# A change to a kernel

A Trainium2 kernel in Tile for eight cores. Each change is traced through the code before it is run; then its result is given, and at the end why.

## The inputs

From the reference program:

~~~python
D_MODEL = 2048
BATCH = 1
SEQ = 256
DEPTH = 1
N_META = 16
HEAD_DIM = 128
FOX_HEADS = 8
SB_HEADS = 8
FOX_WIDTH = FOX_HEADS * HEAD_DIM
SB_WIDTH = SB_HEADS * HEAD_DIM
D_FF = 5632
Q_BLOCK = 128
RMS_EPS = 1e-6
FFN_RESIDUAL_WEIGHT = 0.5
FORGET_BIAS_INIT = 3.0
IN_SIZES = [FOX_WIDTH, FOX_WIDTH, FOX_WIDTH, FOX_HEADS,
            SB_WIDTH, SB_WIDTH, SB_WIDTH,
            D_MODEL, D_MODEL]
IN_PROJ_WIDTH = sum(IN_SIZES)
IN_SPLIT_POINTS = [int(v) for v in np.cumsum(IN_SIZES)[:-1]]
kernel_name = "hybrid_fox_stickbreak_macaron"
_drawn_inputs = setup_float32
def setup_float32(seed: int = 0) -> dict:
    key = jax.random.key(0)
    ks = jax.random.split(key, 20)
    f32 = jnp.float32
    nrm = lambda k, shape, fan_in: jax.random.normal(k, shape, f32) * (fan_in ** -0.5)
    gain = lambda k, shape: 1.0 + 0.02 * jax.random.normal(k, shape, f32)
    return {
        "x": jax.random.normal(ks[0], (BATCH, SEQ, D_MODEL), f32),
        "meta_tokens": jax.random.normal(ks[1], (N_META, D_MODEL), f32),
        "ffn1_norm": gain(ks[2], (DEPTH, D_MODEL)),
        "ffn1_w_gate": nrm(ks[3], (DEPTH, D_MODEL, D_FF), D_MODEL),
        "ffn1_w_up": nrm(ks[4], (DEPTH, D_MODEL, D_FF), D_MODEL),
        "ffn1_w_down": nrm(ks[5], (DEPTH, D_FF, D_MODEL), D_FF),
        "mix_norm": gain(ks[6], (DEPTH, D_MODEL)),
        "w_in": nrm(ks[7], (DEPTH, D_MODEL, IN_PROJ_WIDTH), D_MODEL),
        "b_forget": FORGET_BIAS_INIT + 0.1 * jax.random.normal(ks[8], (DEPTH, FOX_HEADS), f32),
        "fox_q_norm": gain(ks[9], (DEPTH, FOX_HEADS, HEAD_DIM)),
        "fox_k_norm": gain(ks[10], (DEPTH, FOX_HEADS, HEAD_DIM)),
        "w_branch_fox": nrm(ks[11], (DEPTH, FOX_WIDTH, D_MODEL), FOX_WIDTH),
        "w_branch_sb": nrm(ks[12], (DEPTH, SB_WIDTH, D_MODEL), SB_WIDTH),
        "w_out": nrm(ks[13], (DEPTH, D_MODEL, D_MODEL), D_MODEL),
        "ffn2_norm": gain(ks[14], (DEPTH, D_MODEL)),
        "ffn2_w_gate": nrm(ks[15], (DEPTH, D_MODEL, D_FF), D_MODEL),
        "ffn2_w_up": nrm(ks[16], (DEPTH, D_MODEL, D_FF), D_MODEL),
        "ffn2_w_down": nrm(ks[17], (DEPTH, D_FF, D_MODEL), D_FF),
    }
def setup_float32(seed=0):
    import zlib
    import numpy as np
    out = dict(_drawn_inputs(seed))
    spreads = {}
    factors = {'ffn1_norm': 6.221,
     'mix_norm': 5.869,
     'b_forget': 19.374,
     'fox_q_norm': 8.0,
     'fox_k_norm': 8.0,
     'ffn2_norm': 7.493}
    for name, (base, spread) in spreads.items():
        noise = np.random.default_rng([zlib.crc32(name.encode()), seed]).standard_normal(out[name].shape)
        drawn = base * np.exp(spread * noise) if base else spread * noise
        out[name] = __import__('jax').numpy.asarray(drawn.astype(out[name].dtype))
    for name, factor in factors.items():
        out[name] = (out[name] * factor).astype(out[name].dtype)
    return out
def setup_inputs():
    return {k: jnp.asarray(v).astype(jnp.bfloat16) for k, v in setup_float32(0).items()}
~~~

## The kernel

This version passes the check below. Parts that the changes do not touch are left out, as marked.

~~~python
# ... lines 1 to 3 stand in the diff
BF = mybir.dt.bfloat16
F32 = mybir.dt.float32
I32 = mybir.dt.int32
ACT = mybir.ActivationFunctionType
OP = mybir.AluOpType
AX = mybir.AxisListType
ALL = ("core_a", "core_b", "hbm")
EPS = 1e-6
L = 272
NEG = -1.0e30
SCALE = 128 ** -0.5
def input_shard_spec():
    d2 = (None, None, ALL)
    d1 = (None, ALL)
    return {
# ... lines 19 to 31 stand in the diff
            shared[name] = sp.tile(shape, BF, name=name)
            return shared[name]
        ha = sh("ha", [128, 8, 2 * L])
        hb = sh("hb", [128, 8, 2 * L])
        hc = sh("hc", [128, 8, L])
        hd = sh("hd", [128, 4, L])
        hA = sh("hA", [128, 8, L])
        hB = sh("hB", [128, 8, L])
        oA = sh("oA", [128, 8, 256])
        oB = sh("oB", [128, 8, 256])
        xg = sh("xg", [128, 16, L])
        pr1 = sp.tile([128, 8, 3], F32, name="pr1")
        pr2 = sp.tile([128, 8, 2], F32, name="pr2")
# ... lines 45 to 52 stand in the diff
    def t(shape, dt, name, tag=None, bufs=None):
        kw = {}
        if tag:
            kw["tag"] = tag
        if bufs:
            kw["bufs"] = bufs
        return sp.tile(shape, dt, name=name, **kw)
    cnt = [0]
    def bank(dt=F32):
        cnt[0] += 1
        return pp.tile([128, 512 if dt == F32 else 1024], dt, name=f"pb{cnt[0]}", tag="bank")
    loads = []
    def load(dst, src, depth=4):
        i = nc.sync.dma_start(out=dst, in_=src)
        if len(loads) >= depth:
            tc.add_manual_dep(i.ins, loads[-depth].ins.name,
                              mybir.DependencyInfo(mybir.DependencyClass.Sync, mybir.DependencyReason.DATA),
                              reason="bound the loads in flight")
        loads.append(i)
        return i
    def bcast(dst, src, pat, sizes=None):
        s = sems.pop(0)
        kw = {"sizes": sizes} if sizes else {}
        inc = cc.remote_dma_broadcast_einops(dst, src, remote_sem=s, repeat=pat, **kw)
        return lambda: cc.wait_inc(s, inc, acquire=[dst])
    x = ins["x"]
    xv = x[0, :, :].rearrange("(t p) f -> p t f", p=128)
    xt = t([128, 2, 2048], BF, "xt", "x8")
    xm = t([32, 2048], BF, "xm", "w4")
    nc.sync.dma_start(out=xm[0:16, :], in_=ins["meta_tokens"][:, :])
# ... lines 83 to 89 stand in the diff
        w1.append([w[:, k, :, :] for k in range(4)])
    w1 = [k for c in w1 for k in c]
    ident = t([128, 128], BF, "ident")
# ... lines 93 to 100 stand in the diff
    V.memset(onesf[:], 1.0)
    V.memset(onesb[:], 1.0)
    G.memset(mfox[:], 0.0)
    G.affine_select(out=mfox[:], in_=mfox[:], compare_op=OP.is_ge, fill=NEG, base=0, pattern=[[-1, 128]], channel_multiplier=1)
    G.memset(msb[:], 0.0)
    G.affine_select(out=msb[:], in_=msb[:], compare_op=OP.is_gt, fill=NEG, base=0, pattern=[[-1, 128]], channel_multiplier=1)
    def gu1_load(p):
        w1 = []
        for c in range(2):
            w = t([128, 8, 2, 256], BF, f"{p}w1{c}", f"wqk{c}")
            for h in range(2):
                for s, nm in enumerate((f"{p}_w_gate", f"{p}_w_up")):
                    r0 = c * 1024 + h * 512
                    load(w[:, 4 * h:4 * h + 4, s, :], ins[nm][0, r0:r0 + 512, 0:256].rearrange("(k p) n -> p k n", p=128))
            w1 += [w[:, k, :, :] for k in range(8)]
        return w1
    def gu2_load(p, between=lambda: None):
        w2 = []
        for c in range(4):
            w = t([128, 4, 960], BF, f"{p}w2{c}", f"w2{c}")
            for h in range(2):
                for s, nm in enumerate((f"{p}_w_gate", f"{p}_w_up")):
                    r0 = c * 512 + h * 256
                    load(w[:, 2 * h:2 * h + 2, s * 512:s * 512 + 448], ins[nm][0, r0:r0 + 256, 256:704].rearrange("(k p) n -> p k n", p=128))
            w2.append(w)
            if c == 0:
                between()
        return w2
# ... lines 129 to 134 stand in the diff
            G.dma_start(out=d[r * 16:(r + 1) * 16, :, :], in_=wr[r, 640:704, :].rearrange("(c p) n -> p c n", p=16))
    def down_load(p):
        w = ins[f"{p}_w_down"][0, :, :].rearrange("(r q) n -> q r n", q=704)
        tiles = []
        for j in range(5):
            d = t([128, 8, 256], BF, f"{p}wd{j}", f"wd{j}")
            for h in range(2):
                load(d[:, 4 * h:4 * h + 4, :], w[j * 128:(j + 1) * 128, 4 * h:4 * h + 4, :])
            tiles.append(d)
        d = t([128, 4, 256], BF, f"{p}wdr", "wdr")
        tiles.append(d)
        return tiles
# ... lines 147 to 164 stand in the diff
        P.transpose(pm[:, 18 * k:18 * k + 17], xm[0:17, k * 128:(k + 1) * 128], ident[0:17, 0:17])
    pmv = pm[:, 0:288].rearrange("p (k c) -> p k c", c=18)
    S1 = t([128, 4], F32, "S1")
    V.memset(S1[:], 1.0)
    A.activation(oB[0:16, :, :].rearrange("p r f -> p (r f)"), xm[0:16, :], ACT.Square, accum_out=S1[0:16, 2:3])
    g1 = t([128, 16], F32, "g1")
    V.tensor_copy(g1[:], pmv[:, :, 16])
    V.tensor_tensor(xg[:, :, 0:16], pmv[:, :, 0:16], g1[:].rearrange("p (k a) -> p k a", a=1).broadcast_to([128, 16, 16]), op=OP.mult)
    S1c = t([128, 2, 4], F32, "S1c")
    junk = oA[:].rearrange("p r f -> p (r f)")
    def xpose(q):
        px = [bank(BF), bank(BF)]
        for k in range(4):
            for tt in range(2):
                P.transpose(px[k % 2][:, k // 2 * 256 + tt * 128:k // 2 * 256 + tt * 128 + 128], xt[:, tt, (q * 4 + k) * 128:(q * 4 + k + 1) * 128], ident[:])
        for k in range(4):
            kk = q * 4 + k
            src = px[k % 2][:, k // 2 * 256:k // 2 * 256 + 256]
            if k % 2 == 0:
                V.tensor_scalar(xg[:, kk, 16:L], src, g1[:, kk:kk + 1], None, op0=OP.mult)
            else:
                A.activation(xg[:, kk, 16:L], src, ACT.Copy, scale=g1[:, kk:kk + 1])
    def xsquare(q):
        for tt in range(2):
            A.activation(junk[:, 0:512], xt[:, tt, q * 512:(q + 1) * 512], ACT.Square, accum_out=S1c[:, tt, q:q + 1])
    def rsqrt(dst, src, n, name, pre=None):
        xe = t([128, n], F32, name + "xe", "nrxe%d" % n)
        ti = t([128, n], I32, name + "ti", "nrti%d" % n)
        t1 = t([128, n], F32, name + "t1", "nrt1%d" % n)
        if pre is not None:
            V.tensor_scalar(xe[:], src, pre, EPS, op0=OP.mult, op1=OP.add)
            src = xe[:]
        V.tensor_scalar(ti[:], src.bitcast(I32), 1, None, op0=OP.logical_shift_right)
        V.tensor_scalar(dst.bitcast(I32), ti[:], -1.0, float(0x5F3759DF), op0=OP.mult, op1=OP.add)
        for _ in range(2):
            V.tensor_tensor(t1[:], dst, dst, op=OP.mult)
            V.scalar_tensor_tensor(t1[:], t1[:], -0.5, src, op0=OP.mult, op1=OP.mult)
            V.scalar_tensor_tensor(dst, t1[:], 1.5, dst, op0=OP.add, op1=OP.mult)
        return src
    def diags(r, cols, name):
        out = []
        for i, (c, off, n) in enumerate(cols):
            d = t([128, 128], F32, f"{name}d{i}", f"diag{i}")
            V.tensor_scalar(d[:, 0:n], identf[:, 0:n], r[:, c:c + 1], None, op0=OP.mult)
            out.append((d, off, n))
        return out
    def spread(ds, name, width, places=None):
        ps = None if places else bank()
        rb = t([128, width], F32, name, "rb", bufs=2)
        for i, (d, off, n) in enumerate(ds):
            dst = places[i][:, 0:n] if places else ps[:, off:off + n]
            P.matmul(dst, lhsT=onesf[:], rhs=d[:, 0:n], start=True, stop=True)
            if places:
                A.copy(rb[:, off:off + n], dst)
        if not places:
            A.copy(rb[:], ps[:, 0:width])
        return rb
    own = [t([128, 2, L], BF, "own0"), t([128, 2, L], BF, "own1"), t([128, L], BF, "own2"), t([64, L], BF, "own3")]
    def glu(dst, pg, pu, rbg, rbu, np_, n, name):
        tg = t([128, L], F32, name + "tg", "tg", bufs=2)
        vu = t([128, L], F32, name + "vu", "vu", bufs=2)
        V.tensor_tensor(tg[0:np_, 0:n], pg, rbg, op=OP.mult)
        A.activation(tg[0:np_, 0:n], tg[0:np_, 0:n], ACT.Silu)
        V.tensor_tensor(vu[0:np_, 0:n], pu, rbu, op=OP.mult)
        V.tensor_tensor(dst, tg[0:np_, 0:n], vu[0:np_, 0:n], op=OP.mult)
    def ffn_gu(p, w1, w2, wd, pass1, rhs, n, get_rb):
        b1 = [bank() for _ in range(4)]
        def step1(k, off, wd, ap):
            for j in range(2):
                for s in range(2):
                    P.matmul(b1[2 * j + s][:, off:off + wd], lhsT=w1[k][:, s, j * 128:(j + 1) * 128], rhs=ap, start=k == 0, stop=k == 15)
        pass1(step1)
        b2 = [bank() for _ in range(4)]
        rb = None
        for k in range(16):
            for j in range(2):
                for s in range(2):
                    P.matmul(b2[2 * j + s][:, 0:n], lhsT=w2[k // 4][:, k % 4, s * 512 + j * 128:s * 512 + (j + 1) * 128], rhs=rhs(k), start=k == 0, stop=k == 15)
            if k == 5:
                rb = get_rb([b[:, 272:512] for b in b1])
                for j in range(2):
                    glu(own[0][:, j, 0:n], b1[2 * j][:, 0:n], b1[2 * j + 1][:, 0:n], rb[:, 0:n], rb[:, 0:n], 128, n, f"{p}a{j}")
        w_a = bcast(ha[:, :, 0:2 * n].rearrange("p r (j f) -> p r j f", j=2), own[0][:, :, 0:n], "R p j f -> S p R j f")
        rest_load(p, wd[5])
        pair_up(w2)
        for j in range(2):
            glu(own[1][:, j, 0:n], b2[2 * j][:, 0:n], b2[2 * j + 1][:, 0:n], rb[:, 0:n], rb[:, 0:n], 128, n, f"{p}b{j}")
        w_b = bcast(hb[:, :, 0:2 * n].rearrange("p r (j f) -> p r j f", j=2), own[1][:, :, 0:n], "R p j f -> S p R j f")
        w_a()
        b3 = [bank() for _ in range(3)]
        for k in range(16):
            P.matmul(b3[2][:, 0:n], lhsT=w2[k // 4][:, k % 4, 384:512], rhs=rhs(k), start=k == 0, stop=k == 15)
        glu(own[3][:, 0:n], b3[2][0:64, 0:n], b3[2][64:128, 0:n], rb[0:64, 0:n], rb[64:128, 0:n], 64, n, f"{p}d")
        w_d = bcast(hd[:, :, 0:n], own[3][:, 0:n], "R (c p) f -> S (R p) c f", {"p": 16})
        for i in range(2):
            for k in range(16):
                P.matmul(b3[i][:, 0:n], lhsT=w2[k // 4][:, k % 4, 256 + 512 * i:384 + 512 * i], rhs=rhs(k), start=k == 0, stop=k == 15)
        w_b()
        glu(own[2][:, 0:n], b3[0][:, 0:n], b3[1][:, 0:n], rb[:, 0:n], rb[:, 0:n], 128, n, f"{p}c")
        w_c = bcast(hc[:, :, 0:n], own[2][:, 0:n], "R p f -> S p R f")
        w_d()
        w_c()
    def hid_tiles(n):
        out = []
        for h, base in ((ha, 0), (hb, 2)):
            for j in range(2):
                for r in range(8):
                    out.append((base + j, r, h[:, r, j * n:(j + 1) * n]))
        for c in range(4):
            out.append((5, c, hd[:, c, 0:n]))
        for r in range(8):
            out.append((4, r, hc[:, r, 0:n]))
        return out
    r1 = t([128, 4], F32, "r1")
    d1 = []
    def ffn1_pass1(step):
# ... lines 281 to 283 left out
        for q in range(4):
            for k in range(4):
                step(q * 4 + k, 0, L, xg[:, q * 4 + k, :])
            if q < 2:
                xpose(q + 2)
                xsquare(q + 1)
        xsquare(3)
        V.tensor_reduce(S1[:, 0:2], S1c[:], axis=AX.X, op=OP.add)
        rsqrt(r1[:, 0:3], S1[:, 0:3], 3, "n1", pre=1.0 / 2048)
# ... lines 293 to 304 stand in the diff
        for tt in range(2):
            P.transpose(pr[:, m * 272 + 16 + tt * 128:m * 272 + 144 + tt * 128], xo[:, tt, m * 128:(m + 1) * 128], ident[:])
    xres = t([128, 2, L], F32, "xres", "xres")
    xresg = t([128, 2, L], F32, "xresg", "hg")
# ... lines 309 to 321 stand in the diff
                load(wgt[m][i][:, 4 * h:4 * h + 4, :], wi[:, m, 4 * h:4 * h + 4, bass.ds(pid * 256 + o, 256)])
    wbr = [t([128, 8, 256], BF, f"wbr{i}", ("w4", "w4b")[i]) for i in range(2)]
    for i, nm in enumerate(("w_branch_fox", "w_branch_sb")):
        v = ins[nm][0, :, :].rearrange("(r p) n -> p r n", p=128)
        for h in range(2):
            load(wbr[i][:, 4 * h:4 * h + 4, :], v[:, 4 * h:4 * h + 4, :])
    wo = t([128, 16, 256], BF, "wo", "x8")
    for h in range(4):
        load(wo[:, 4 * h:4 * h + 4, :], ins["w_out"][0, h * 512:(h + 1) * 512, :].rearrange("(k p) n -> p k n", p=128))
# ... lines 331 to 333 left out
    h1res = t([128, 2, L], F32, "h1res")
    sqh = t([128, 2, L], BF, "sqh", "sqh")
    HT = hid_tiles(L)
    w_h = []
    pds = [bank(), bank()]
    def down1(m, lo, hi):
        for i in range(lo, hi):
            wt, r, ap = HT[i]
            P.matmul(pds[m][:, 0:L], lhsT=wd1[wt][:, r, m * 128:(m + 1) * 128], rhs=ap, start=i == 0, stop=i == 43)
# ... lines 343 to 345 left out
    for m in range(2):
        pd = pds[m]
        if m == 1:
            down1(1, 20, 44)
        V.scalar_tensor_tensor(hs[:, m, :], pd[:, 0:L], gq[:, m:m + 1], xresg[:, m, :], op0=OP.mult, op1=OP.add)
        w_h.append(bcast((hA, hB)[m][:], hs[:, m, :], "R p f -> S p R f"))
        V.scalar_tensor_tensor(h1res[:, m, :], pd[:, 0:L], 0.5, xres[:, m, :], op0=OP.mult, op1=OP.add)
        A.activation(sqh[:, m, :], h1res[:, m, :], ACT.Square)
        if m == 1:
# ... lines 355 to 391 stand in the diff
        G.memset(sh_[:], 0.0)
        G.affine_select(out=sh_[:], in_=sh_[:], compare_op=OP.not_equal, fill=1.0, base=base, pattern=[[-1, 128]], channel_multiplier=1)
    for m in range(2):
        G.tensor_scalar(h1g[:, m, :], h1res[:, m, :], sm[:, 2 + m:3 + m], None, op0=OP.mult)
    ssum = t([128, 4], F32, "ssum")
    ms2 = t([128, 4], F32, "ms2")
    r2 = t([128, 4], F32, "r2")
    V.tensor_reduce(ssum[:, 0:3], pr1[:].rearrange("p r c -> p c r"), axis=AX.X, op=OP.add)
# ... lines 400 to 559 stand in the diff
        pb = [bank(), bank()]
# ... lines 561 to 573 stand in the diff
        w()
    h2res = t([128, 2, 256], F32, "h2res", "tgt")
    xgf = xg[:].rearrange("p a b -> p (a b)")
    h2 = [xgf[:, i * 2048:(i + 1) * 2048].rearrange("p (r j f) -> p r j f", r=8, j=2) for i in range(2)]
    h2both = xgf[:, 0:4096].rearrange("p (h r j f) -> p r j h f", h=2, r=8, j=2)
    sqh2 = t([128, 2, 256], BF, "sqh2", "sqh")
    waits = []
    for i in range(2):
        po = bank()
        for m in range(2):
            for kk in range(16):
                r, j = kk // 2, kk % 2
                P.matmul(po[:, m * 128:(m + 1) * 128], lhsT=wo[:, kk, m * 128:(m + 1) * 128], rhs=mg[i][:, r, j * 128:(j + 1) * 128], start=kk == 0, stop=kk == 15)
# ... lines 587 to 595 stand in the diff
    wd2 = down_load("ffn2")
    def ffn2_pass1(step):
        for k in range(16):
            step(k, 0, 128, h2[0][:, k // 2, k % 2, :])
            if k == 3:
                pq = bank()
                for i in range(2):
                    for m in range(2):
                        P.matmul(pq[:, i:i + 1], lhsT=sqh2[:, m, i * 128:(i + 1) * 128], rhs=onesb[:, 0:1], start=m == 0, stop=m == 1)
                sown2 = t([128, 2], F32, "sown2")
                V.tensor_copy(sown2[:], pq[:, 0:2])
                bcast(pr2[:], sown2[:], "R p f -> S p R f")()
# ... lines 608 to 610 left out
        V.tensor_reduce(s3[:], pr2[:].rearrange("p r c -> p c r"), axis=AX.X, op=OP.add)
        r3 = t([128, 2], F32, "r3")
        rsqrt(r3[:], s3[:], 2, "n4", pre=1.0 / 2048)
        d4.extend(diags(r3, [(0, 0, 128), (1, 128, 128)], "rb3"))
    d4 = []
    ffn_gu("ffn2", w1b, w2b, wd2, ffn2_pass1, lambda k: h2both[:, k // 2, k % 2, :, :], 256, lambda pl: spread(d4, "rb3", 256, pl))
    res = t([128, 2, 256], F32, "res", "xres")
    for i in range(2):
        pr_ = bank()
        for m in range(2):
            P.transpose(pr_[:, m * 128:(m + 1) * 128], h2res[:, m, i * 128:(i + 1) * 128], identf[:])
        A.copy(res[:, i, :], pr_[:, 0:256])
    HT = hid_tiles(256)
    out = outs[0]
    for i in range(2):
        pd = bank()
        for q, (wt, r, ap) in enumerate(HT):
            P.matmul(pd[:, 0:256], lhsT=ap[:, i * 128:(i + 1) * 128], rhs=wd2[wt][:, r, :], start=q == 0, stop=q == 43)
        fo = t([128, 256], BF, f"fo{i}", f"snd{i}")
        V.scalar_tensor_tensor(fo[:], pd[:, 0:256], 0.5, res[:, i, :], op0=OP.mult, op1=OP.add)
        fin = (oA, oB)[i]
        bcast(fin[:], fo[:], "R p f -> S p R f")()
        nc.sync.dma_start(out=out[0, i * 128:(i + 1) * 128, :].rearrange("p (r f) -> p r f", r=8), in_=fin[:])
~~~

## The check

Each version is built for the chip and then run in the instruction-level simulator with its race detector on. The run must end, and the outputs must be finite and agree with the reference within bounds. A version can fail by a data race, a semaphore race, a deadlock, NaN or inf, wrong values, a read of memory that it has not written, or a refusal by the build. The simulator fills memory that was never written with NaN and refuses most reads of bytes that still belong to an earlier tile. Tile gives a tile its slot at its first write; tiles of one tag take their slots in the order in which the code first writes them, while other ready work may be reordered; a deadlock over slots is found when the kernel is built.

## Change 1, to the kernel above

~~~diff
--- before.py
+++ after.py
@@ -1,3 +1,4 @@
+import numpy as np
 import concourse.bass as bass
 import concourse.tile as tile
 from concourse import mybir
@@ -19,13 +20,18 @@
         "ffn1_w_gate": d2, "ffn1_w_up": d2, "ffn1_w_down": d2,
         "ffn2_w_gate": d2, "ffn2_w_up": d2, "ffn2_w_down": d2,
         "w_branch_fox": d2, "w_branch_sb": d2, "w_out": d2,
-        "mix_norm": d1, "ffn2_norm": d1, "b_forget": d1,
-        "fox_q_norm": (None, ALL, None), "fox_k_norm": (None, ALL, None),
+        "mix_norm": d1, "ffn2_norm": d1,
     }
 def kernel(tc, ins, outs):
     nc = tc.nc
     pid = nc.sync.partition_id()
-    pida = nc.scalar.partition_id()
+    kinds = np.zeros((8, 128, 4), np.float32)
+    kinds[:4, :, 0] = 1.0
+    kinds[4:, :, 1] = 1.0
+    kinds[:4, :, 2] = 1.0 / 128
+    kinds[:4, :, 3] = EPS
+    kinds[4:, :, 3] = 1.0
+    kinds = nc.inline_tensor(kinds, name="head_kind")
     with tc.sbuf_pool(name="sb", bufs=1) as sp, tc.psum_pool(name="ps", bufs=8) as pp:
         shared = {}
         def sh(name, shape):
@@ -45,8 +51,8 @@
         aps = [t[:] for t in shared.values()] + [pr1[:], pr2[:]]
         with tc.collective(replica_groups=[list(range(8))], shared_outs=aps, sems=24) as cc:
             with tc.manual_schedule():
-                body(tc, nc, ins, outs, sp, pp, cc, pid, pida, shared, pr1, pr2)
-def body(tc, nc, ins, outs, sp, pp, cc, pid, pida, S, pr1, pr2):
+                body(tc, nc, ins, outs, sp, pp, cc, pid, kinds, shared, pr1, pr2)
+def body(tc, nc, ins, outs, sp, pp, cc, pid, kinds, S, pr1, pr2):
     V, A, P, G = nc.vector, nc.scalar, nc.tensor, nc.gpsimd
     ha, hb, hc, hd, hA, hB, oA, oB, xg = (S[n] for n in ("ha", "hb", "hc", "hd", "hA", "hB", "oA", "oB", "xg"))
     sems = list(cc.sems)
@@ -83,7 +89,7 @@
     nc.scalar.dma_start(out=xm[16:17, :], in_=ins["ffn1_norm"][:, :])
     w1 = []
     for c in range(4):
-        (nc.sync if c else nc.scalar).dma_start(out=xt[:, :, c * 512:(c + 1) * 512], in_=xv[:, :, c * 512:(c + 1) * 512])
+        nc.sync.dma_start(out=xt[:, :, c * 512:(c + 1) * 512], in_=xv[:, :, c * 512:(c + 1) * 512])
         w = t([128, 4, 2, 256], BF, f"ffn1w1{c}", f"w1{c}")
         for s, nm in enumerate(("ffn1_w_gate", "ffn1_w_up")):
             nc.sync.dma_start(out=w[:, :, s, :], in_=ins[nm][0, c * 512:(c + 1) * 512, 0:256].rearrange("(k p) n -> p k n", p=128))
@@ -93,8 +99,11 @@
     identf = t([128, 128], F32, "identf")
     onesf = t([128, 128], F32, "onesf")
     onesb = t([128, 128], BF, "onesb")
-    mfox = t([128, 128], F32, "mfox")
+    mfox = t([128, 128], BF, "mfox")
     msb = t([128, 128], BF, "msb")
+    mask = t([128, 128], BF, "mask")
+    tri = t([128, L], BF, "tri")
+    kd = t([128, 4], F32, "kd")
     for idt in (ident, identf):
         G.memset(idt[:], 0.0)
         G.affine_select(out=idt[:], in_=idt[:], compare_op=OP.not_equal, fill=1.0, base=0, pattern=[[-1, 128]], channel_multiplier=1)
@@ -129,6 +138,8 @@
     def pair_up(w2):
         for w in w2:
             V.tensor_copy(w[:, :, 448:512], w[:, :, 896:960])
+    G.memset(tri[:], 1.0)
+    G.affine_select(out=tri[:], in_=tri[:], compare_op=OP.is_ge, fill=0.0, base=0, pattern=[[1, L]], channel_multiplier=-1)
     def rest_load(p, d):
         wr = ins[f"{p}_w_down"][0, :, :].rearrange("(r q) n -> r q n", q=704)
         for r in range(8):
@@ -147,18 +158,20 @@
     wi = ins["w_in"][0, :, :].rearrange("(r m p) n -> p m r n", m=2, p=128)
     xo = t([128, 2, 256], BF, "xo")
     xmo = t([16, 256], BF, "xmo")
-    wf = t([128, 2, 8, 1], BF, "wf")
-    small = t([128, 8], BF, "small")
+    wf = t([128, 2, 8, 2], BF, "wf")
+    small = t([128, 10], BF, "small")
     def small_loads():
         load(xo[:], xv[:, :, bass.ds(pid * 256, 256)])
         load(xmo[:], ins["meta_tokens"][:, bass.ds(pid * 256, 256)])
         for m in range(2):
-            load(wf[:, m, :, :], wi[:, m, :, bass.ds(pid + 3072, 1)])
+            load(wf[:, m, :, :], wi[:, m, :, bass.ds(pid * 2 + 3072, 2)])
+        load(kd[:], kinds[bass.ds(pid, 1), :, :].rearrange("a p c -> (a p) c"))
+        h0 = (pid % 4) * 2
+        load(small[:, 4:6], ins["fox_q_norm"][0, bass.ds(h0, 2), :].rearrange("a p -> p a"))
+        load(small[:, 6:8], ins["fox_k_norm"][0, bass.ds(h0, 2), :].rearrange("a p -> p a"))
+        load(small[:, 8:10], ins["b_forget"][:, bass.ds(h0, 2)].broadcast_to([128, 2]))
     G.dma_start(out=small[:, 0:2], in_=ins["mix_norm"][:, :].rearrange("a (m p) -> (a p) m", p=128))
     G.dma_start(out=small[:, 2:4], in_=ins["ffn2_norm"][:, :].rearrange("a (m p) -> (a p) m", p=128))
-    G.dma_start(out=small[:, 4:5], in_=ins["fox_q_norm"][0, :, :].rearrange("a p -> p a"))
-    G.dma_start(out=small[:, 5:6], in_=ins["fox_k_norm"][0, :, :].rearrange("a p -> p a"))
-    G.dma_start(out=small[:, 6:7], in_=ins["b_forget"][:, :].broadcast_to([128, 1]))
     w2 = gu2_load("ffn1", small_loads)
     pm = bank(BF)
     for k in range(16):
@@ -293,12 +306,15 @@
         d1.extend(diags(r1, [(0, 16, 128), (1, 144, 128), (2, 0, 16)], "rb1"))
     wd1 = down_load("ffn1")
     ffn_gu("ffn1", w1, w2, wd1, ffn1_pass1, lambda k: xg[:, k, :], L, lambda pl: spread(d1, "rb1", L, pl))
-    sm = t([128, 8], F32, "sm")
-    V.tensor_copy(sm[:, 0:7], small[:, 0:7])
-    gq = t([128, 4], F32, "gq")
-    V.tensor_scalar(gq[:, 0:2], sm[:, 0:2], 0.5, None, op0=OP.mult)
-    V.tensor_tensor(gq[:, 2:3], sm[:, 4:5], sm[:, 5:6], op=OP.mult)
-    V.tensor_scalar(gq[:, 3:4], sm[:, 6:7], -1.0, None, op0=OP.mult)
+    sm = t([128, 10], F32, "sm")
+    V.tensor_copy(sm[:], small[:])
+    gq = t([128, 8], F32, "gq")
+    V.tensor_scalar(gq[:, 0:4], sm[:, 0:4], 0.5, None, op0=OP.mult)
+    V.tensor_tensor(gq[:, 4:6], sm[:, 4:6], sm[:, 6:8], op=OP.mult)
+    V.tensor_scalar(gq[:, 4:6], gq[:, 4:6], kd[:, 0:1], kd[:, 1:2], op0=OP.mult, op1=OP.add)
+    V.tensor_scalar(mask[:], mfox[:], kd[:, 0:1], None, op0=OP.mult)
+    V.scalar_tensor_tensor(mask[:], msb[:], kd[:, 1:2], mask[:], op0=OP.mult, op1=OP.add)
+    V.tensor_scalar(gq[:, 6:7], kd[:, 0:1], NEG, None, op0=OP.mult)
     pr = bank(BF)
     for m in range(2):
         P.transpose(pr[:, m * 272:m * 272 + 16], xmo[:, m * 128:(m + 1) * 128], ident[0:16, 0:16])
@@ -309,13 +325,13 @@
     for m in range(2):
         A.copy(xres[:, m, :], pr[:, m * 272:(m + 1) * 272])
         A.activation(xresg[:, m, :], pr[:, m * 272:(m + 1) * 272], ACT.Copy, scale=sm[:, m:m + 1])
-    wqk = [t([128, 8, 6, 128], BF, f"wqk{m}", f"wqk{m}") for m in range(2)]
+    wqk = [t([128, 8, 3, 256], BF, f"wqk{m}", f"wqk{m}") for m in range(2)]
     wgt = [[t([128, 8, 256], BF, f"wgt{m}{i}", f"w1{2 * m + i}") for i in range(2)] for m in range(2)]
-    offs = (0, 1024, 3080, 4104, 2048, 5128)
+    col0 = pid * 256 + (pid // 4) * 2056
     for m in range(2):
-        for i, o in enumerate(offs):
+        for i in (1, 0, 2):
             for h in range(2):
-                load(wqk[m][:, 4 * h:4 * h + 4, i, :], wi[:, m, 4 * h:4 * h + 4, bass.ds(pid * 128 + o, 128)])
+                load(wqk[m][:, 4 * h:4 * h + 4, i, :], wi[:, m, 4 * h:4 * h + 4, bass.ds(col0 + 1024 * i, 256)])
     for i, o in enumerate((6152, 8200)):
         for m in range(2):
             for h in range(2):
@@ -355,37 +371,26 @@
             w_h[0]()
     kt = [(0, 128), (128, 128), (256, 16)]
     QT = [(16, 144), (144, 272)]
-    wff = t([128, 2, 8], F32, "wff")
-    V.tensor_copy(wff[:], wf[:, :, :, 0])
-    wfb = t([128, 8, 128], BF, "wfb", "tgt")
-    V.tensor_copy(wfb[:], wf[:, 1, :, :].broadcast_to([128, 8, 128]))
     h1g = t([128, 2, L], F32, "h1g", "hg")
     bq = [bank() for _ in range(6)]
     pq = bank()
     sown = t([128, 4], F32, "sown")
     V.memset(sown[:], 256.0)
-    facc = t([128, L], F32, "facc", "facc")
-    def facc_add(r):
-        if r == 0:
-            V.tensor_scalar(facc[:], hA[:, r, :], wff[:, 0, r:r + 1], None, op0=OP.mult)
-        else:
-            V.scalar_tensor_tensor(facc[:], hA[:, r, :], wff[:, 0, r:r + 1], facc[:], op0=OP.mult, op1=OP.add)
-    def cmm(m, r, i):
-        P.matmul(bq[i][:, 0:L], lhsT=wqk[m][:, r, i, :], rhs=(hA, hB)[m][:, r, :], start=m == 0 and r == 0, stop=m == 1 and r == 7)
-    for r in range(8):
-        for i in range(6):
-            cmm(0, r, i)
-        if r == 2:
-            for i, (o, n) in enumerate(kt):
+    HH = (hA, hB)
+    def proj(m, i):
+        for r in range(8):
+            P.matmul(bq[i][:, 0:L], lhsT=wqk[m][:, r, i // 2, (i % 2) * 128:(i % 2) * 128 + 128], rhs=HH[m][:, r, :], start=m == 0 and r == 0, stop=m == 1 and r == 7)
+    for n_, i in enumerate((2, 3, 0, 1, 4, 5)):
+        proj(0, i)
+        if n_ == 1:
+            for c, (o, n) in enumerate(kt):
                 for m in range(2):
-                    P.matmul(pq[0:n, i:i + 1], lhsT=sqh[:, m, o:o + n], rhs=onesb[:, 0:1], start=m == 0, stop=m == 1)
+                    P.matmul(pq[0:n, c:c + 1], lhsT=sqh[:, m, o:o + n], rhs=onesb[:, 0:1], start=m == 0, stop=m == 1)
             V.tensor_copy(sown[:, 0:2], pq[:, 0:2])
             V.tensor_copy(sown[0:16, 2:3], pq[0:16, 2:3])
             w_s = bcast(pr1[:], sown[:, 0:3], "R p f -> S p R f")
             w_h[1]()
             w_s()
-            for q in range(8):
-                facc_add(q)
     shA = t([128, 128], F32, "shA")
     shB = t([128, 128], F32, "shB")
     for sh_, base in ((shA, -16), (shB, 112)):
@@ -400,160 +405,176 @@
     V.tensor_scalar(ms2[:, 0:3], ssum[:, 0:3], 1.0 / 2048, EPS, op0=OP.mult, op1=OP.add)
     rsqrt(r2[:, 0:3], ms2[:, 0:3], 3, "n2")
     d2 = diags(r2, [(0, 0, 128), (1, 128, 128), (2, 256, 16)], "rb2")
-    sqq = t([128, 2, L], BF, "sqq", "sqh")
-    qf = t([128, L], BF, "qf")
-    kf = t([128, L], BF, "kf")
-    qs = t([128, L], BF, "qs")
-    ks = t([128, L], BF, "ks")
-    vT = [t([128, L], BF, f"vT{i}") for i in range(2)]
-    mse = t([128, 8], F32, "mse")
-    sff = t([128, 8], F32, "sff")
-    ff = t([128, 8], F32, "ff")
-    for r in range(8):
-        cmm(1, r, 0)
-    A.activation(sqq[:, 0, :], bq[0][:, 0:L], ACT.Square)
-    for r in range(8):
-        cmm(1, r, 1)
-    A.activation(sqq[:, 1, :], bq[1][:, 0:L], ACT.Square)
-    rb2 = spread(d2, "rb2", L)
-    A.activation(qf[:], bq[0][:, 0:L], ACT.Copy, scale=gq[:, 2:3])
+    sqq = t([128, 4, L], BF, "sqq")
+    qk = t([128, 4, L], BF, "qk")
+    vT = t([128, 2, L], BF, "vT", "sqh")
+    mse = t([128, 5], F32, "mse")
+    sff = t([128, 10], F32, "sff")
+    ff = t([128, 10], F32, "ff")
+    for i in (2, 3, 0, 1):
+        proj(1, i)
+        A.activation(sqq[:, i, :], bq[i][:, 0:L], ACT.Square)
+        if i < 2:
+            A.activation(qk[:, i, :], bq[i][:, 0:L], ACT.Copy, scale=gq[:, 4 + i:5 + i])
     P.matmul(pq[:, 8:9], lhsT=shA[:], rhs=ms2[:, 0:1], start=True, stop=False)
     P.matmul(pq[:, 8:9], lhsT=shB[:], rhs=ms2[:, 1:2], start=False, stop=True)
     P.matmul(pq[:, 9:10], lhsT=shA[:], rhs=ms2[:, 1:2], start=True, stop=False)
     P.matmul(pq[:, 9:10], lhsT=shB[:], rhs=ms2[:, 2:3], start=False, stop=True)
     V.memset(sff[:], 1.0)
-    V.tensor_scalar(mse[:, 0:2], pq[:, 8:10], EPS, None, op0=OP.mult)
-    V.tensor_scalar(mse[:, 2:5], ms2[:, 0:3], EPS, None, op0=OP.mult)
-    for r in range(8):
-        cmm(1, r, 2)
-    P.matmul(pq[:, 16:17], lhsT=sqq[:, 0, 16:144], rhs=onesb[:, 0:1], start=True, stop=True)
-    P.matmul(pq[:, 17:18], lhsT=sqq[:, 0, 144:272], rhs=onesb[:, 0:1], start=True, stop=True)
-    for i, (o, n) in enumerate(kt):
-        P.matmul(pq[0:n, 18 + i:19 + i], lhsT=sqq[:, 1, o:o + n], rhs=onesb[:, 0:1], start=True, stop=True)
-    V.scalar_tensor_tensor(qs[:], bq[2][:, 0:L], SCALE, rb2[:], op0=OP.mult, op1=OP.mult)
-    for r in range(8):
-        cmm(1, r, 3)
-    V.scalar_tensor_tensor(sff[:, 0:4], pq[:, 16:20], 1.0 / 128, mse[:, 0:4], op0=OP.mult, op1=OP.add)
-    V.scalar_tensor_tensor(sff[0:16, 4:5], pq[0:16, 20:21], 1.0 / 128, mse[0:16, 4:5], op0=OP.mult, op1=OP.add)
-    rsqrt(ff[:, 0:5], sff[:, 0:5], 5, "n3")
-    d3 = diags(ff, [(2, 0, 128), (3, 128, 128), (4, 256, 16)], "fkb")
-    V.tensor_tensor(ks[:], bq[3][:, 0:L], rb2[:], op=OP.mult)
-    V.tensor_scalar(ff[:, 0:2], ff[:, 0:2], SCALE, None, op0=OP.mult)
-    for r in range(8):
-        cmm(1, r, 4)
-    P.matmul(pq[:, 128:128 + L], lhsT=onesf[:], rhs=facc[:], start=True, stop=False)
-    for r in range(8):
-        P.matmul(pq[:, 128:128 + L], lhsT=wfb[:, r, :], rhs=hB[:, r, :], start=False, stop=r == 7)
-    fl = t([128, L], F32, "fl", "vu", bufs=2)
-    V.tensor_tensor(fl[:], pq[:, 128:128 + L], rb2[:], op=OP.mult)
-    spf = t([128, L], F32, "spf", "spz0")
-    A.activation(spf[:], fl[:], ACT.Softplus, scale=-1.0, bias=gq[:, 3:4])
-    D = t([128, L], F32, "D")
-    V.tensor_tensor_scan(D[:], spf[:], spf[:], 0.0, op0=OP.add, op1=OP.bypass)
-    Dm = [t([128, L], F32, f"Dm{i}") for i in range(2)]
-    for i, (o, nk) in enumerate(QT):
-        G.tensor_tensor(Dm[i][:, o:o + 128], D[:, o:o + 128], mfox[:], op=OP.add)
-        G.tensor_copy(Dm[i][:, 0:o], D[:, 0:o])
-    fkb = spread(d3, "fkb", L)
-    V.tensor_tensor(kf[:], bq[1][:, 0:L], fkb[:], op=OP.mult)
-    for r in range(8):
-        cmm(1, r, 5)
-    pz, pl = bank(), bank()
-    zo = (0, 144)
-    for i, (o, nk) in enumerate(QT):
-        c = zo[i]
-        P.matmul(pz[:, c:c + nk], lhsT=qs[:, o:o + 128], rhs=ks[:, 0:nk], start=True, stop=False)
-        P.matmul(pz[:, c + o:c + o + 128], lhsT=ident[:], rhs=msb[:], start=False, stop=True)
-    for i, (o, nk) in enumerate(QT):
-        P.matmul(pl[:, zo[i]:zo[i] + nk], lhsT=qf[:, o:o + 128], rhs=kf[:, 0:nk], start=True, stop=True)
-    spz = []
-    for i, (o, nk) in enumerate(QT):
-        s = t([128, L], F32, f"spz{i}", f"spz{i}")
-        A.activation(s[:, 0:nk], pz[:, zo[i]:zo[i] + nk], ACT.Softplus)
-        spz.append(s)
-    Vt = [t([128, 3, 128], BF, f"V{i}") for i in range(2)]
-    V.tensor_tensor(vT[0][:], bq[4][:, 0:L], rb2[:], op=OP.mult)
-    sig = [t([128, 2, 256], BF, f"sig{i}") for i in range(2)]
-    def gate_mm(i, m2, pg):
+    V.tensor_scalar(mse[:, 0:2], pq[:, 8:10], kd[:, 3:4], None, op0=OP.mult)
+    V.tensor_scalar(mse[:, 2:5], ms2[:, 0:3], kd[:, 3:4], None, op0=OP.mult)
+    proj(1, 4)
+    for h in range(2):
+        for c, (o, nk) in enumerate(QT):
+            P.matmul(pq[:, 16 + 4 * h + c:17 + 4 * h + c], lhsT=sqq[:, h, o:o + 128], rhs=onesb[:, 0:1], start=True, stop=True)
+        for c, (o, n) in enumerate(kt):
+            cc_ = 18 + 4 * h + c if c < 2 else 24 + h
+            P.matmul(pq[0:n, cc_:cc_ + 1], lhsT=sqq[:, 2 + h, o:o + n], rhs=onesb[:, 0:1], start=True, stop=True)
+    for h in range(2):
+        V.scalar_tensor_tensor(sff[:, 4 * h:4 * h + 4], pq[:, 16 + 4 * h:20 + 4 * h], kd[:, 2:3], mse[:, 0:4], op0=OP.mult, op1=OP.add)
+        V.scalar_tensor_tensor(sff[0:16, 8 + h:9 + h], pq[0:16, 24 + h:25 + h], kd[0:16, 2:3], mse[0:16, 4:5], op0=OP.mult, op1=OP.add)
+    for c, (o, n) in enumerate(kt):
         for kk in range(16):
             m, r = kk // 8, kk % 8
-            P.matmul(pg[:, m2 * 256:(m2 + 1) * 256], lhsT=wgt[m][i][:, r, m2 * 128:(m2 + 1) * 128], rhs=(hA, hB)[m][:, r, 16:L], start=kk == 0, stop=kk == 15)
-    def gate_out(i, pg):
-        tgt = t([128, 2, 256], F32, f"tgt{i}", "tgt")
-        for m2 in range(2):
-            V.tensor_tensor(tgt[:, m2, :], pg[:, m2 * 256:(m2 + 1) * 256], rb2[:, 16:L], op=OP.mult)
-        A.activation(sig[i][:], tgt[:], ACT.Tanh, scale=0.5)
-        G.tensor_scalar(sig[i][:], sig[i][:], 0.5, 0.5, op0=OP.mult, op1=OP.add)
-    def fox(i):
+            P.matmul(pq[0:n, 32 + 2 * c:34 + 2 * c], lhsT=HH[m][:, r, o:o + n], rhs=wf[:, m, r, :], start=kk == 0, stop=kk == 15)
+    A.copy(vT[:, 0, :], bq[4][:, 0:L])
+    proj(1, 5)
+    rsqrt(ff[:], sff[:], 10, "n3")
+    dk = []
+    for h in range(2):
+        dk.append(diags(ff, [(4 * h + 2, 0, 128), (4 * h + 3, 128, 128), (8 + h, 256, 16)], f"fk{h}"))
+    A.copy(vT[:, 1, :], bq[5][:, 0:L])
+    fl = t([128, 3, 2], F32, "fl")
+    spf = t([128, 3, 2], F32, "spf")
+    sph = t([128, 2, 3, 2], BF, "sph")
+    V.memset(fl[:], 0.0)
+    V.tensor_tensor(fl[:, 0:2, :], pq[:, 32:36].rearrange("p (a b) -> p a b", a=2), r2[:, 0:2].rearrange("p (a b) -> p a b", b=1).broadcast_to([128, 2, 2]), op=OP.mult)
+    V.tensor_scalar(fl[0:16, 2, :], pq[0:16, 36:38], r2[0:16, 2:3], None, op0=OP.mult)
+    V.tensor_tensor(fl[:], fl[:], sm[:, 8:10].rearrange("p (a b) -> p a b", a=1).broadcast_to([128, 3, 2]), op=OP.add)
+    A.activation(spf[:], fl[:], ACT.Softplus, scale=-1.0)
+    V.tensor_scalar(ff[:, 0:2], ff[:, 0:2], SCALE, None, op0=OP.mult)
+    V.tensor_scalar(ff[:, 4:6], ff[:, 4:6], SCALE, None, op0=OP.mult)
+    V.tensor_scalar(spf[:], spf[:], kd[:, 0:1], None, op0=OP.mult)
+    V.tensor_copy(sph[:, 0, :, :], spf[:])
+    V.tensor_tensor(sph[:, 1, :, :], spf[:], sph[:, 0, :, :], op=OP.subtract)
+    sig = [t([128, 2, 2, 128], F32, f"sig{i}", ("tgt", "sgb")[i]) for i in range(2)]
+    pg = [None, None]
+    def gate_mm(half, i, m2):
+        if pg[half] is None:
+            pg[half] = bank()
+        c = 2 * i + m2
+        o = QT[half][0]
+        for kk in range(16):
+            m, r = kk // 8, kk % 8
+            P.matmul(pg[half][:, c * 128:(c + 1) * 128], lhsT=wgt[m][i][:, r, m2 * 128:(m2 + 1) * 128], rhs=HH[m][:, r, o:o + 128], start=kk == 0, stop=kk == 15)
+    def gate_out(half):
+        o = QT[half][0]
+        V.tensor_tensor(sig[half][:].rearrange("p a b c -> p (a b) c"), pg[half][:].rearrange("p (a c) -> p a c", a=4), rb2[:, o:o + 128].rearrange("p (a c) -> p a c", a=1).broadcast_to([128, 4, 128]), op=OP.mult)
+        A.activation(sig[half][:], sig[half][:], ACT.Tanh, scale=0.5)
+    gate_mm(0, 0, 0)
+    fkb = []
+    for h in range(2):
+        fkb.append(spread(dk[h], f"fkb{h}", L))
+        V.tensor_tensor(qk[:, 2 + h, :], bq[2 + h][:, 0:L], fkb[h][:], op=OP.mult)
+    D = []
+    for h in range(2):
+        pD = bank()
+        n_ = 0
+        for c, (o, n) in enumerate(kt):
+            for part in range(2):
+                P.matmul(pD[:, o:L], lhsT=sph[:, part, c, h:h + 1].broadcast_to([128, 128]), rhs=tri[:, 0:L - o], start=n_ == 0, stop=n_ == 5)
+                n_ += 1
+        D.append(t([128, L], F32, f"D{h}"))
+        A.copy(D[h][:], pD[:, 0:L])
+    gate_mm(0, 0, 1)
+    pl = []
+    zo = (0, 144)
+    for h in range(2):
+        b = bank()
+        for i, (o, nk) in enumerate(QT):
+            c = zo[i]
+            P.matmul(b[:, c:c + nk], lhsT=qk[:, h, o:o + 128], rhs=qk[:, 2 + h, 0:nk], start=True, stop=False)
+            P.matmul(b[:, c + o:c + o + 128], lhsT=ident[:], rhs=mask[:], start=False, stop=True)
+        pl.append(b)
+    T = [[t([128, L], F32, f"T{i}{h}", (("tg", "vu")[h] if i == 0 else f"Tb{h}"), bufs=2 if i == 0 else None) for h in range(2)] for i in range(2)]
+    sp_ = [[t([128, L], F32, f"sp{i}{h}", f"sp{i}{h}") for h in range(2)] for i in range(2)]
+    e_ = [[t([128, L], BF, f"e{i}{h}", f"e{i}{h}") for h in range(2)] for i in range(2)]
+    mx = t([128, 4], F32, "mx")
+    su = t([128, 4], F32, "su")
+    def logits(i, h):
         o, nk = QT[i]
-        T = t([128, L], F32, f"T{i}", "tg", bufs=2)
-        V.scalar_tensor_tensor(T[:, 0:nk], pl[:, zo[i]:zo[i] + nk], ff[:, i:i + 1], Dm[i][:, 0:nk], op0=OP.mult, op1=OP.add)
-        mx = t([128, 1], F32, f"mx{i}")
-        V.tensor_reduce(mx[:], T[:, 0:nk], axis=AX.X, op=OP.max, negate=True)
-        e = t([128, L], BF, f"e{i}", f"e{i}")
-        sm_ = t([128, 1], F32, f"sme{i}")
-        A.activation(e[:, 0:nk], T[:, 0:nk], ACT.Exp, bias=mx[:, 0:1], accum_out=sm_[:])
-        return e, sm_
-    def sb(i):
-        o, nk = QT[i]
-        inc = t([128, L], F32, f"inc{i}", f"inc{i}")
-        V.tensor_tensor_scan(inc[:, 0:nk][:, ::-1], spz[i][:, 0:nk][:, ::-1], spz[i][:, 0:nk][:, ::-1], 0.0, op0=OP.add, op1=OP.bypass)
-        V.tensor_tensor(inc[:, 0:nk], pz[:, zo[i]:zo[i] + nk], inc[:, 0:nk], op=OP.subtract)
-        w = t([128, L], BF, f"w{i}", f"w{i}")
-        A.activation(w[:, 0:nk], inc[:, 0:nk], ACT.Exp)
-        return w
-    def fnorm(i, e, sm_):
+        V.scalar_tensor_tensor(T[i][h][:, 0:nk], pl[h][:, zo[i]:zo[i] + nk], ff[:, 4 * h + i:4 * h + i + 1], D[h][:, 0:nk], op0=OP.mult, op1=OP.add)
+        A.activation(sp_[i][h][:, 0:nk], T[i][h][:, 0:nk], ACT.Softplus, scale=kd[:, 1:2], bias=gq[:, 6:7])
+    def rowmax(i):
         nk = QT[i][1]
-        rs = t([128, 1], F32, f"rs{i}")
-        V.reciprocal(rs[:], sm_[:])
-        pn = t([128, L], BF, f"pn{i}", f"pn{i}")
-        V.tensor_scalar(pn[:, 0:nk], e[:, 0:nk], rs[:, 0:1], None, op0=OP.mult)
-        return pn
-    def vtrans(i):
+        for h in range(2):
+            V.tensor_reduce(mx[:, 2 * i + h:2 * i + h + 1], T[i][h][:, 0:nk], axis=AX.X, op=OP.max)
+        V.tensor_scalar(mx[:, 2 * i:2 * i + 2], mx[:, 2 * i:2 * i + 2], kd[:, 0:1], None, op0=OP.mult)
+    def weights(i):
+        nk = QT[i][1]
+        for h in range(2):
+            r_ = sp_[i][h][:, 0:nk][:, ::-1]
+            V.tensor_tensor_scan(r_, r_, r_, mx[:, 2 * i + h:2 * i + h + 1], op0=OP.add, op1=OP.bypass)
+        for h in range(2):
+            V.tensor_tensor(T[i][h][:, 0:nk], T[i][h][:, 0:nk], sp_[i][h][:, 0:nk], op=OP.subtract)
+            A.activation(e_[i][h][:, 0:nk], T[i][h][:, 0:nk], ACT.Exp, accum_out=su[:, 2 * i + h:2 * i + h + 1])
+    def normalize(i):
+        nk = QT[i][1]
+        s = su[:, 2 * i:2 * i + 2]
+        V.tensor_scalar(s, s, kd[:, 0:1], kd[:, 1:2], op0=OP.mult, op1=OP.add)
+        V.reciprocal(s, s)
+        for h in range(2):
+            V.tensor_scalar(e_[i][h][:, 0:nk], e_[i][h][:, 0:nk], su[:, 2 * i + h:2 * i + h + 1], None, op0=OP.mult)
+    Vt = [t([128, 3, 128], BF, f"V{i}") for i in range(2)]
+    def vtrans(h):
         pv = bank(BF)
         for j, (o, n) in enumerate(kt):
-            P.transpose(pv[0:n, j * 128:(j + 1) * 128], vT[i][:, o:o + n], ident[:])
-        A.copy(Vt[i][:, 0:2, :], pv[:, 0:256].rearrange("p (a b) -> p a b", a=2))
-        A.copy(Vt[i][0:16, 2, :], pv[0:16, 256:384])
+            P.transpose(pv[0:n, j * 128:(j + 1) * 128], vT[:, h, o:o + n], ident[:])
+        for j, (o, n) in enumerate(kt):
+            A.activation(Vt[h][0:n, j, :], pv[0:n, j * 128:(j + 1) * 128], ACT.Copy, scale=r2[0:n, j:j + 1])
     w_o = []
-    def attend(i, ws):
+    def attend(i):
         o, nk = QT[i]
         po, pt = bank(), bank(BF)
         os_ = t([128, 2, 128], BF, f"os{i}", f"snd{i}")
         kts = [(a, min(n, nk - a)) for a, n in kt if a < nk]
         nf = len(kts) - 1
         pT = t([128, 2, 3, 128], BF, f"pT{i}")
-        for h in (1, 0):
+        ptv = pt[:, 0:768].rearrange("p (h j c) -> p h j c", h=2, j=3)
+        for h in range(2):
             for j, (a, n) in enumerate(kts):
-                P.transpose(pt[0:n, h * 384 + j * 128:h * 384 + (j + 1) * 128], ws[h][:, a:a + n], ident[:])
-            cp = V.tensor_copy if h else A.copy
-            cp(pT[:, h, 0:nf, :], pt[:, h * 384:h * 384 + nf * 128].rearrange("p (a b) -> p a b", a=nf))
-            cp(pT[0:16, h, nf, :], pt[0:16, h * 384 + nf * 128:h * 384 + nf * 128 + 128])
-        for h in (1, 0):
+                P.transpose(ptv[0:n, h, j, :], e_[i][h][:, a:a + n], ident[:])
+        V.tensor_copy(pT[:, 0, 0:nf, :], ptv[:, 0, 0:nf, :])
+        V.tensor_copy(pT[0:16, :, nf, :], ptv[0:16, :, nf, :])
+        V.tensor_copy(pT[:, 1, 0:nf, :], ptv[:, 1, 0:nf, :])
+        for h in range(2):
             for j, (a, n) in enumerate(kts):
                 P.matmul(po[:, h * 128:(h + 1) * 128], lhsT=Vt[h][0:n, a // 128, :], rhs=pT[0:n, h, j, :], start=j == 0, stop=j == len(kts) - 1)
         A.copy(os_[:], po[:, 0:256].rearrange("p (a b) -> p a b", a=2))
         w_o.append(bcast((oA, oB)[i][:].rearrange("p r (a b) -> p r a b", a=2), os_[:], "R p a b -> S p R a b"))
-    pgF, pgS = bank(), bank()
-    gate_mm(0, 0, pgF)
-    w0 = sb(0)
-    e0 = fox(0)
+    logits(0, 0)
+    logits(0, 1)
+    rowmax(0)
+    logits(1, 0)
+    logits(1, 1)
+    weights(0)
+    rowmax(1)
+    gate_mm(0, 1, 0)
     vtrans(0)
-    V.tensor_tensor(vT[1][:], bq[5][:, 0:L], rb2[:], op=OP.mult)
     vtrans(1)
-    gate_mm(0, 1, pgF)
-    w1_ = sb(1)
-    p0 = fnorm(0, *e0)
-    e1 = fox(1)
-    attend(0, (p0, w0))
-    gate_mm(1, 0, pgS)
-    p1 = fnorm(1, *e1)
-    attend(1, (p1, w1_))
+    rb2 = spread(d2, "rb2", L)
+    gate_mm(0, 1, 1)
+    weights(1)
+    normalize(0)
+    gate_mm(1, 0, 0)
+    attend(0)
+    normalize(1)
+    gate_mm(1, 0, 1)
+    attend(1)
+    gate_out(0)
+    gate_mm(1, 1, 0)
     w_o[0]()
     w_o[1]()
-    gate_out(0, pgF)
-    gate_mm(1, 1, pgS)
-    gate_out(1, pgS)
     mg = [ha[:, :, 0:256], hb[:, :, 0:256]]
     waits = []
     for i in range(2):
@@ -561,13 +582,18 @@
         o = (oA, oB)[i]
         for s in range(2):
             for m in range(2):
-                for r in range(8):
-                    P.matmul(pb[s][:, m * 128:(m + 1) * 128], lhsT=wbr[s][:, r, m * 128:(m + 1) * 128], rhs=o[:, r, s * 128:(s + 1) * 128], start=r == 0, stop=r == 7)
+                for kk in range(8):
+                    r, j = 4 * s + kk // 2, kk % 2
+                    P.matmul(pb[s][:, m * 128:(m + 1) * 128], lhsT=wbr[s][:, kk, m * 128:(m + 1) * 128], rhs=o[:, r, j * 128:(j + 1) * 128], start=kk == 0, stop=kk == 7)
+        if i == 0:
+            gate_mm(1, 1, 1)
+        else:
+            gate_out(1)
         ms_ = t([128, 2, 128], BF, f"ms{i}", f"snd{i}")
-        ta = t([128, 2, 128], F32, f"ta{i}", "inc0")
-        tb = t([128, 2, 128], F32, f"tb{i}", "inc1")
-        V.tensor_tensor(ta[:], pb[0][:, 0:256].rearrange("p (a b) -> p a b", a=2), sig[0][:, :, i * 128:(i + 1) * 128], op=OP.mult)
-        V.tensor_tensor(tb[:], pb[1][:, 0:256].rearrange("p (a b) -> p a b", a=2), sig[1][:, :, i * 128:(i + 1) * 128], op=OP.mult)
+        ta = t([128, 2, 128], F32, f"ta{i}", "sp00")
+        tb = t([128, 2, 128], F32, f"tb{i}", "sp01")
+        V.scalar_tensor_tensor(ta[:], sig[i][:, 0, :, :], 1.0, pb[0][:, 0:256].rearrange("p (a b) -> p a b", a=2), op0=OP.add, op1=OP.mult)
+        V.scalar_tensor_tensor(tb[:], sig[i][:, 1, :, :], 1.0, pb[1][:, 0:256].rearrange("p (a b) -> p a b", a=2), op0=OP.add, op1=OP.mult)
         V.tensor_tensor(ms_[:], ta[:], tb[:], op=OP.add)
         waits.append(bcast(mg[i].rearrange("p r (a b) -> p r a b", a=2), ms_[:], "R p a b -> S p R a b"))
     for w in waits:
@@ -587,9 +613,9 @@
         h2s = t([128, 2, 128], BF, f"h2s{i}", f"snd{i}")
         c0 = 16 + i * 128
         for m in range(2):
-            V.scalar_tensor_tensor(h2s[:, m, :], po[:, m * 128:(m + 1) * 128], sm[:, 2 + m:3 + m], h1g[:, m, c0:c0 + 128], op0=OP.mult, op1=OP.add)
+            V.scalar_tensor_tensor(h2s[:, m, :], po[:, m * 128:(m + 1) * 128], gq[:, 2 + m:3 + m], h1g[:, m, c0:c0 + 128], op0=OP.mult, op1=OP.add)
         waits.append(bcast(h2[i], h2s[:], "R p j f -> S p R j f"))
-        V.tensor_tensor(h2res[:, :, i * 128:(i + 1) * 128], po[:, 0:256].rearrange("p (a b) -> p a b", a=2), h1res[:, :, c0:c0 + 128], op=OP.add)
+        V.scalar_tensor_tensor(h2res[:, :, i * 128:(i + 1) * 128], po[:, 0:256].rearrange("p (a b) -> p a b", a=2), 0.5, h1res[:, :, c0:c0 + 128], op0=OP.mult, op1=OP.add)
         A.activation(sqh2[:, :, i * 128:(i + 1) * 128], h2res[:, :, i * 128:(i + 1) * 128], ACT.Square)
     for w in waits:
         w()
~~~

### Trace

1. Hunks in order.
- Imports: numpy added.
- Spec: `b_forget`, `fox_q_norm` and `fox_k_norm` unsharded; `pida` dropped; `kinds` [8,128,4] inlined.
- Loads: the first `xt` chunk moves to sync; `mfox` becomes BF; `mask`, `tri` [128,272] and `kd` [128,4] are new.
- `small` widens to 10, `wf` to two columns; several loads move into `small_loads`.
- `gq` widens to 8; `mask` is blended from `mfox` and `msb`.
- `wqk` becomes [128,8,3,256], indexed by `col0`.
- Projections run per `i`; `facc`, `wff` and `wfb` go.
- Attention rewritten for two heads of one kind per core: `sqq`, `qk`, `dk`, `sph`, `D`, `T`, `sp_`, `e_`, `sig`. `rb2` is spread much later. Tags in play: `bank` (8), `diag0..2`, `rb` (2), `tg`/`vu` (2), `sqh`, `tgt`.
- Branch matmuls use `r = 4*s + kk//2, j = kk%2`.
- The output half uses `gq[:, 2+m]` and 0.5 in `h2res`.

2. Are the column offsets right? For core 0, `col0` = 0, giving q, k, v at 0, 1024, 2048. For core 3 it is 768. For core 4 it is 1024+2056 = 3080, giving 3080, 4104, 5128, the stick-breaking q, k, v. Core 7 ends at 3848+2048+256 = 6152, the gate start. `wf` for core 3 reads 3078:3080. For core 7 it reads 3086:3088, which is in bounds, and `kd[:, 0]` = 0 discards it. The indices close.

3. Who writes `kd` and `small[:, 4:10]`? The sync loads in `small_loads`, called by `gu2_load("ffn1", small_loads)` before `sm` and `mask` are computed. `h0` is 0, 2, 4, 6 on cores 0 to 3 and the same on cores 4 to 7, within 8 heads. All ten columns of `small` have a writer, so `V.tensor_copy(sm[:], small[:])` reads written bytes.

4. Do the blended formulas stay finite? Fox core: the softplus scale is 0 and its bias is -1e30, so `sp_` is 0. The scan then starts at the row maximum and leaves that value everywhere, and T minus it goes to Exp. Stick core: `spf` times 0 makes D zero, the scan starts at 0, and `su` becomes 0*su+1 = 1. -1e30 times 0 is zero, not NaN. `sff` on a stick core is `ms2`, so `ff` is the rms factor. This closes by arithmetic.

5. Does D come out as the prefix sum? `tri[p,n]` is 1 for n >= p. Chunk 0 writes columns 0:272 with start, chunk 1 adds to 128:272, chunk 2 to 256:272. Rows 16 and up of chunk 2 hold softplus of minus the bias, but meet `tri` columns 0:16, which are zero for p >= 16. The group's first matmul covers the whole output, so the accumulate bits are as the Trainium skill's PSUM page requires: first clears and overwrites, the rest add.

6. Branch mapping: for s = 0, kk = 0, 1, 7 give (r,j) = (0,0), (0,1), (3,1); for s = 1, kk = 7 gives (7,1). Head 2r+j matches `wbr[s][:, kk]`. Consistent.

7. Slots of `diag`. `diags` is unchanged: `d = t([128, 128], F32, f"{name}d{i}", f"diag{i}")`, with no `bufs`, in `tc.sbuf_pool(name="sb", bufs=1)`. Each of `diag0`, `diag1`, `diag2` therefore has one slot. The writers in code order are d1's, `d2 = diags(r2, ...)`, then `dk` for h = 0, then `dk` for h = 1, and last d4's (`diag0` and `diag1`). Who frees d2's slots before h = 0 writes them? The readers of d2 are the matmuls in `spread(d2, ...)`. The removed code had `rb2 = spread(d2, "rb2", L)` before `d3 = diags(...)`. The new code has `rb2 = spread(d2, "rb2", L)` after `vtrans(1)`, far below `dk.append(diags(ff, ...))`.

8. Following that with slots: `rb2d0` takes `diag0` at its write. `fk0d0` needs `diag0`, and must wait until the matmul `P.matmul(dst, lhsT=onesf[:], rhs=d[:, 0:n], ...)` of the d2 spread has read `rb2d0`. That matmul follows, in code order on TensorE, `fkb.append(spread(dk[h], ...))`, whose matmul reads `fk0d0`. So the fk0 spread waits for the write of `fk0d0`, that write waits for the d2 spread, and the d2 spread sits behind the fk0 spread. A cycle.

9. Could reordering lift the d2 spread ahead? It writes a fresh `bank()` tile. Tiles of tag `bank` are first written in code order, and the bank of the fk0 spread comes before it. That earlier bank's first write is the matmul that reads `fk0d0`. So the d2 spread's bank cannot be first written before it, and the cycle holds on any permitted order. It is not core-dependent: every core builds this code.

10. A second look at the same tags: `dk` for h = 1 is also written before any spread of h = 0. Its write needs the fk0 spread, which in turn needs only `fk0` tiles and a bank. VectorE would hold there until TensorE reaches that spread; this alone would resolve.

11. Banks: `bq` six, `pq`, `pg[0]` make eight. The fk0 spread wants a ninth, and `bq[0]`, `bq[1]` are free after the `qk` copies, `bq[4]`, `bq[5]` after the `vT` copies. No cycle of its own. `rb` has two slots for fkb0, fkb1, rb2; fkb0 is released by its `qk` product, so rb2 would fit.

12. Space: about 17 KiB per partition of attention tiles goes and about 18 KiB comes, so growth is under about 1 KiB and small. GpSimd touches no PSUM in the new lines.

13. Weighing: arithmetic, indices and first writes all hold in the printed lines. The single-slot `diag` tags are certain to fail on every schedule, because the old tiles are read only after the new tiles of the same tag have been consumed. The expected result is a deadlock over slots, found when the kernel is built.

Verdict before the run: it deadlocks (chance of passing: 4 in 100).

### Result

The version deadlocked.

~~~text
concourse.bass_interp.DeadlockException: Deadlock detected!
Tile fk0d0_1014 (needed by I-1015, InstTensorScalarPtr from kernel.py::221) is waiting for a slot of tag 'diag0' of pool 'sb' (bufs=1); all of that tag's slots are held by rb2d0_867.
If the tiles on a line above must be live at the same time, raise bufs= for their tag or give some of them another tag.
Core 0, ins I-1017, InstTensorScalarPtr from kernel.py::221 deadlocked waiting for instruction I-1015, InstTensorScalarPtr from kernel.py::221 to start in instruction I-1017
Core 0, ins I-1019, InstTensorScalarPtr from kernel.py::221 deadlocked waiting for instruction I-1017, InstTensorScalarPtr from kernel.py::221 to start in instruction I-1019
Core 0, ins I-1030, InstMemset from kernel.py::450 deadlocked waiting for instruction I-1025, InstTensorScalarPtr from kernel.py::221 to start in instruction I-1030
Core 0, ins I-1031, InstTensorTensor from /
~~~

## Trying a fix

Steps 7 to 9 found it: `fk0d0` waits for the `diag0` slot of `rb2d0`, whose reader stands behind the `fk0` spread. The d2 spread must come first. The `dk` loop also writes `fk1` before `fk0` is read; writing each set beside its spread needs no extra space.

~~~diff
--- before.py
+++ after.py
@@ -417,4 +417,5 @@
         if i < 2:
             A.activation(qk[:, i, :], bq[i][:, 0:L], ACT.Copy, scale=gq[:, 4 + i:5 + i])
+    rb2 = spread(d2, "rb2", L)
     P.matmul(pq[:, 8:9], lhsT=shA[:], rhs=ms2[:, 0:1], start=True, stop=False)
     P.matmul(pq[:, 8:9], lhsT=shB[:], rhs=ms2[:, 1:2], start=False, stop=True)
@@ -441,7 +442,4 @@
     proj(1, 5)
     rsqrt(ff[:], sff[:], 10, "n3")
-    dk = []
-    for h in range(2):
-        dk.append(diags(ff, [(4 * h + 2, 0, 128), (4 * h + 3, 128, 128), (8 + h, 256, 16)], f"fk{h}"))
     A.copy(vT[:, 1, :], bq[5][:, 0:L])
     fl = t([128, 3, 2], F32, "fl")
@@ -475,5 +473,6 @@
     fkb = []
     for h in range(2):
-        fkb.append(spread(dk[h], f"fkb{h}", L))
+        dk = diags(ff, [(4 * h + 2, 0, 128), (4 * h + 3, 128, 128), (8 + h, 256, 16)], f"fk{h}")
+        fkb.append(spread(dk, f"fkb{h}", L))
         V.tensor_tensor(qk[:, 2 + h, :], bq[2 + h][:, 0:L], fkb[h][:], op=OP.mult)
     D = []
@@ -563,5 +562,4 @@
     vtrans(0)
     vtrans(1)
-    rb2 = spread(d2, "rb2", L)
     gate_mm(0, 1, 1)
     weights(1)
~~~

Each `diag` set is now read before the next is written. `rb2` holds one `rb` slot until `gate_out(1)`; `fkb0` and `fkb1` take turns in the other, since the `fkb0` product precedes the `fkb1` spread. Banks: six `bq`, `pq` and the d2 spread make eight, and the last is released by its copy. No space is added. The remaining risk is a fault the deadlock hid, such as the broadcast stationary operand. Chance of passing: 77 in 100.

The patched version passed the check.

The run confirms that the patched version builds and passes; it was not run on a chip. The patch cures the fault, giving up the late place of `rb2` and the early build of both heads' diagonals. "The d2 spread must come first" is too strong: the message also offers more `bufs` or another tag, at a cost in space. Whether moving the `dk` build, in the second and third hunks, was needed was not tested alone.

## Why change 1 failed

The deciding rule comes from the check's text, that a slot is taken at first write and in code order within a tag, and from the message: a tile's slot must be free of the earlier tile before the next tile of its tag takes it. Before the change, `rb2 = spread(d2, "rb2", L)` stood ahead of `d3 = diags(...)`, so the old diagonals had been read by then.

On a chip. The build stops while the instructions are being ordered, so no program exists and nothing reaches a chip.

The trace in hindsight. The forecast was right. Steps 7 and 8 decided it: the message reports the tag, the waiting tile and the holding tile; the rest of the cycle is read from the code. The space figures of step 12 recount to about 17.4 KiB removed and 18.0 KiB added. Step 9 argued through the `bank` tag, which the check's text supports. Step 10's "this alone would resolve" stays unsettled, since the patched version writes the second head's diagonals only after the first head's spread. The deadlock says nothing on the arithmetic of steps 2 to 6; the pass of the patched version, which leaves those formulas alone, supports it on the inputs of the check.

To carry over. When a reader of a tile is moved later in the code, find the tile that next takes its slot, and check that the moved reader neither needs, nor stands on its engine behind, anything that waits for that tile's first write.
